# A change to a kernel

A Trainium2 kernel in Tile. Each change is traced through the code before it is run; then its result is given, and at the end why.

## The inputs

From the reference program:

~~~python
D_MODEL = 1024
BATCH = 1
SEQ = 512
DEPTH = 1
EPS = 1e-6
CONV_WIDTH = D_MODEL
CONV_K = 3
GDN_HEADS = 8
GDN_DK = 128
GDN_DV = 128
GDN_CONV_K = 4
GDN_CHUNK = 64
GDN_QK = GDN_HEADS * GDN_DK
GDN_VW = GDN_HEADS * GDN_DV
D_FF = 256 * ((8 * D_MODEL // 3 + 255) // 256)
FFN_CONV_K = 3
IN_SPLITS = (CONV_WIDTH, CONV_WIDTH, CONV_WIDTH, GDN_QK, GDN_QK, GDN_VW, GDN_VW, GDN_HEADS, GDN_HEADS, D_MODEL, D_MODEL)
IN_WIDTH = sum(IN_SPLITS)
kernel_name = "hybrid_shortconv_gdn_gated_merge_convffn"
_drawn_inputs = setup_inputs
def setup_inputs(seed: int = 0) -> dict:
    key = jax.random.key(seed)
    ks = jax.random.split(key, 16)
    f32 = jnp.float32
    nrm = lambda k, shape, scale: jax.random.normal(k, shape, f32) * scale
    x = jax.random.normal(ks[0], (BATCH, SEQ, D_MODEL), f32)
    norm_mix_g = 1.0 + nrm(ks[1], (DEPTH, D_MODEL), 0.02)
    w_in = nrm(ks[2], (DEPTH, D_MODEL, IN_WIDTH), D_MODEL ** -0.5)
    conv_a_w = nrm(ks[3], (DEPTH, CONV_K, CONV_WIDTH), CONV_K ** -0.5)
    gdn_conv_w = nrm(ks[4], (DEPTH, GDN_CONV_K, 2 * GDN_QK + GDN_VW), GDN_CONV_K ** -0.5)
    gdn_A_log = jnp.log(jax.random.uniform(ks[5], (DEPTH, GDN_HEADS), f32, 1.0, 16.0))
    dt = jnp.exp(jax.random.uniform(ks[6], (DEPTH, GDN_HEADS), f32, np.log(1e-3), np.log(1e-1)))
    gdn_dt_bias = dt + jnp.log(-jnp.expm1(-dt))
    gdn_norm_g = 1.0 + nrm(ks[7], (DEPTH, GDN_DV), 0.02)
    w_a_out = nrm(ks[8], (DEPTH, CONV_WIDTH, D_MODEL), CONV_WIDTH ** -0.5)
    w_b_out = nrm(ks[9], (DEPTH, GDN_VW, D_MODEL), GDN_VW ** -0.5)
    w_o = nrm(ks[10], (DEPTH, D_MODEL, D_MODEL), D_MODEL ** -0.5)
    norm_ffn_g = 1.0 + nrm(ks[11], (DEPTH, D_MODEL), 0.02)
    w_up = nrm(ks[12], (DEPTH, D_MODEL, 2 * D_FF), D_MODEL ** -0.5)
    ffn_conv_w = nrm(ks[13], (DEPTH, FFN_CONV_K, 2 * D_FF), FFN_CONV_K ** -0.5)
    w_down = nrm(ks[14], (DEPTH, D_FF, D_MODEL), D_FF ** -0.5)
    norm_final_g = 1.0 + nrm(ks[15], (D_MODEL,), 0.02)
    return {"x": x, "norm_mix_g": norm_mix_g, "w_in": w_in, "conv_a_w": conv_a_w,
            "gdn_conv_w": gdn_conv_w, "gdn_A_log": gdn_A_log, "gdn_dt_bias": gdn_dt_bias,
            "gdn_norm_g": gdn_norm_g, "w_a_out": w_a_out, "w_b_out": w_b_out, "w_o": w_o,
            "norm_ffn_g": norm_ffn_g, "w_up": w_up, "ffn_conv_w": ffn_conv_w, "w_down": w_down,
            "norm_final_g": norm_final_g}
def setup_inputs(seed=0):
    import zlib
    import numpy as np
    out = dict(_drawn_inputs(seed))
    spreads = {}
    factors = {'gdn_norm_g': 8.0, 'norm_ffn_g': 4.185, 'norm_final_g': 2.856}
    for name, (base, spread) in spreads.items():
        noise = np.random.default_rng([zlib.crc32(name.encode()), seed]).standard_normal(out[name].shape)
        drawn = base * np.exp(spread * noise) if base else spread * noise
        out[name] = __import__('jax').numpy.asarray(drawn.astype(out[name].dtype))
    for name, factor in factors.items():
        out[name] = (out[name] * factor).astype(out[name].dtype)
    return out
~~~

## The kernel

This version passes the check below. Parts that the changes do not touch are left out, as marked.

~~~python
from collections import deque
from contextlib import ExitStack
import concourse.bass as bass
import concourse.tile as tile
from concourse import mybir
from concourse.masks import make_identity
from concourse._compat import with_exitstack
F32 = mybir.dt.float32
F32R = mybir.dt.float32r
AF = mybir.ActivationFunctionType
ALU = mybir.AluOpType
PSUM = bass.MemoryType.PSUM
DRAM = bass.MemoryType.DRAM
P = 128
S = 512
NT = S // P
D = 1024
ND = D // P
H = 8
DFF = 2816
NF = DFF // P
NA = NF - ND
EPS = 1e-6
C_BG, C_CG, C_XV, C_Q, C_K, C_V, C_Z, C_GA, C_GB = range(0, 36, 4)
GW = 256
Y_V, Y_T, Y_G, Y_N, Y_E, SLAB = 4, 17, 16, 3, 4, 4
Y_F = (5,4,4,2)
WARM = 3
WQ = 11
class Task:
    def __init__(self, gen):
        self.gen, self.done, self.mark = gen, False, 0
    def step(self):
        if not self.done:
            got = next(self.gen, self)
            if got is self:
                self.done = True
            elif got is not None:
                self.mark = got
    def until(self, mark):
        while not self.done and self.mark < mark:
            self.step()
    def finish(self):
        while not self.done:
            self.step()
@with_exitstack
def layer_kernel(ctx, tc, x, norm_mix_g, w_in, w_ab, conv_a_w, gdn_conv_w, gdn_A_log, gdn_dt_bias,
                 gdn_norm_g, w_a_out, w_b_out, w_o, norm_ffn_g, w_up, ffn_conv_w, w_down,
                 norm_final_g, out):
    nc = tc.nc
    pe, act, dve, pool = nc.tensor, nc.scalar, nc.vector, nc.gpsimd
    x2 = x[0]
    out2 = out[0]
    ps = ctx.enter_context(tc.tile_pool(name="ps", bufs=8, space=PSUM))
    dram = ctx.enter_context(tc.tile_pool(name="dram", bufs=1, space=DRAM))
    const = ctx.enter_context(tc.tile_pool(name="const", bufs=1))
    wp = ctx.enter_context(tc.tile_pool(name="wp", bufs=2))
    cnt = [0]
    def nm(s):
        cnt[0] += 1
        return f"{s}{cnt[0]}"
    def bank():
        return ps.tile([P, 512], F32, tag="ps", name=nm("ps"))
    chains, mids, backs, evacs, splits, sums_of = (deque() for _ in range(6))
    nmm = [0]
    def advance(queue, n):
        while n and queue:
            queue[0].step()
            if queue[0].done:
                queue.popleft()
            else:
                n -= 1
    def tick():
        advance(backs, 1)
        advance(mids, 1)
        advance(chains, 1)
        advance(evacs, 2)
        advance(splits, 1)
        advance(sums_of, 1)
    def drain(queue):
        while queue:
            advance(queue, 1)
    def mm(o, a, b, start, stop, free=False):
        pe.matmul(o, lhsT=a, rhs=b, start=start, stop=stop, skip_group_check=free)
        nmm[0] += o.shape[-1]
        if nmm[0] >= SLAB * S:
            nmm[0] -= SLAB * S
            tick()
    KO = (0, 2, 4, 6, 1, 3, 5, 7)
    def mm3(o, pairs, first=True, free=False):
        n = len(pairs)
        for i, (ah, al, bh, bl) in enumerate(pairs):
            mm(o, ah, bl, first and i == 0, False, free)
            mm(o, al, bh, False, False, free)
        for i, (ah, al, bh, bl) in enumerate(pairs):
            mm(o, ah, bh, False, i == n - 1, free)
    class Block:
        def __init__(self, src, quarter=(4, P)):
            self.src, self.quarter = src, quarter
            self.raw, self.ready = None, False
            self.wh, self.wl = {}, {}
        def load(self):
            if self.raw is not None:
                return
            self.raw = wp.tile([P, 4, *self.quarter], F32, tag="raw", bufs=2, name=nm("raw"))
            nc.sync.dma_start(out=self.raw, in_=self.src())
        def part(self, name, src):
            wh = self.wh[name] = wp.tile([P, *self.quarter], F32R, tag="wh", bufs=WQ, name=nm("wh"))
            wl = self.wl[name] = wp.tile([P, *self.quarter], F32R, tag="wl", bufs=WQ, name=nm("wl"))
            act.copy(out=wh, in_=src)
            dve.tensor_tensor(out=wl, in0=src, in1=wh.bitcast(F32), op=ALU.subtract)
        def split(self):
            if self.ready:
                return
            self.ready = True
            for q in range(4):
                self.part(q, self.raw[:, q])
                yield
    class SumBlock(Block):
        def split(self):
# ... lines 121 to 124 left out
            def to(q, a, b, op):
                dve.tensor_tensor(out=r[q], in0=a, in1=b, op=op)
# ... lines 127 to 144 left out
            yield
    def run_jobs(jobs):
        jobs[1][0].load()
        for i, (block, use) in enumerate(jobs):
            Task(block.split()).finish()
            drain(splits)
            if i + 1 < len(jobs):
                splits.append(Task(jobs[i + 1][0].split()))
            if i + 2 < len(jobs):
                jobs[i + 2][0].load()
            use(block.wh, block.wl)
    def piece(w, j, k):
        hk = k // (ND // 2)
        return w[(0, 1)[hk] if j == 0 else (3, 2)[hk]][:, k % (ND // 2)]
    def products(o, wh, wl, j, x_, lo=0, hi=S, order=KO):
        mm3(o[:, lo:hi], [(piece(wh, j, k), piece(wl, j, k), x_[0][:, k, lo:hi], x_[1][:, k, lo:hi])
                          for k in order])
    def col_job(w, i, xs, consume, pre=None):
        def use(wh, wl):
            if pre:
                pre()
            x_ = xs() if callable(xs) else xs
            for j in range(GW // P):
                o = bank()
                products(o, wh, wl, j, x_)
                evacs.append(Task(consume(j, o)))
        return Block(lambda: w[i]), use
# ... lines 172 to 178 left out
        def to(i, dst, a, c):
            dve.tensor_tensor(out=dst, in0=a, in1=c, op=ALU.subtract)
            yield
            act.copy(out=ts[0][:, i], in_=dst)
            dve.tensor_tensor(out=ts[1][:, i], in0=dst, in1=ts[0][:, i].bitcast(F32), op=ALU.subtract)
            yield
            yield
# ... lines 186 to 189 left out
    def sum_job(w, i, xs, sums, consume, place, pre=None):
        def use(wh, wl):
            if pre:
                pre()
            drain(sums_of)
            x_, ts = xs() if callable(xs) else xs, sums()
            A, B, C = bank(), bank(), bank()
            L, R = slice(0, HS), slice(HS, S)
            dst = place()
            u, v = scratch("u"), scratch("v")
            def times(o, form, b, first):
                mm3(o, [(wh[form][:, k], wl[form][:, k], b[0][:, k], b[1][:, k]) for k in range(ND // 2)],
                    first, not first)
            def quarter(K, T):
                return [x_[e][:, K * 4:K * 4 + 4, T * HS:T * HS + HS] for e in range(2)]
            def t(i_):
                return [ts[e][:, i_] for e in range(2)]
            def s12():
                act.copy(out=u[:, L], in_=A[:, L])
                dve.tensor_tensor(out=u[:, R], in0=A[:, R], in1=u[:, L], op=ALU.add)
                yield
            def s43():
                dve.tensor_tensor(out=v.rearrange("p (t c) -> p t c", t=2),
                                  in0=B.rearrange("p (t c) -> p t c", t=2),
                                  in1=u[:, R].unsqueeze(1).broadcast_to([P, 2, HS]), op=ALU.add)
                yield
            def outs():
                dve.tensor_tensor(out=dst[:, HS:HS + S], in0=C, in1=v, op=ALU.add)
                yield
                dve.tensor_tensor(out=dst[:, HS + S:], in0=B[:, L], in1=v[:, R], op=ALU.add)
                yield
            def last():
                act.copy(out=dst[:, L], in_=A[:, L])
                yield
                for j in range(2):
                    yield from consume(j, dst[:, j * S:(j + 1) * S])
# ... lines 226 to 240 left out
    def split(dst, idx, src):
        act.copy(out=dst[0][:, idx], in_=src)
        dve.tensor_tensor(out=dst[1][:, idx], in0=src, in1=dst[0][:, idx].bitcast(F32), op=ALU.subtract)
    def conv(dst, src, wcol, taps):
        act.activation(out=dst, in_=src, func=AF.Copy, scale=wcol(taps - 1))
        for j in range(taps - 2, -1, -1):
            sh = taps - 1 - j
            dve.scalar_tensor_tensor(out=dst[:, sh:], in0=src[:, :S - sh], scalar=wcol(j),
                                     in1=dst[:, sh:], op0=ALU.mult, op1=ALU.add)
            yield
    ident = const.tile([P, P], F32, name="ident")
    make_identity(nc, ident)
    nhalf = const.tile([P, 8], F32, name="nhalf")
    pool.memset(nhalf, -0.5)
    phalf = const.tile([P, 8], F32, name="phalf")
    pool.memset(phalf, 0.5)
    wA = const.tile([P, P], F32, name="wA")
    wF = const.tile([P, 133], F32, name="wF")
    room = {}
    def scratch(tag):
        return room["pool"].tile([P, S], F32, tag=tag, bufs=2, name=nm(tag))
    def pair_out():
        return room["pool"].tile([P, 2 * S], F32, tag="o", bufs=room.get("o", 3), name=nm("o"))
    p1 = ExitStack()
    hp = p1.enter_context(tc.tile_pool(name="hp", bufs=1))
    hT = [hp.tile([P, ND, S], F32R, tag=f"h{i}", name=f"hT{i}") for i in range(2)]
    yb = hp.tile([P, ND, S], F32, name="yb")
    p2 = ExitStack()
    gs = p2.enter_context(tc.tile_pool(name="gs", bufs=1))
    small = lambda n: gs.tile([P, 32], F32, name=n)
    beta, negG, neG, eG, kdv, eGl = (small(n) for n in ("beta", "negG", "neG", "eG", "kdv", "eGl"))
    gtd = dram.tile([32, P], F32, name="gtd")
    ucd = [dram.tile([4, 8, 32, 32], F32, name=f"ucd{p}") for p in range(4)]
    tbd = [dram.tile([4, 8, 32, 32], F32, name=f"tbd{p}") for p in range(4)]
    k_block = Block(lambda: w_in[C_K])
    HS = S // 2
    def ab_products(o, lo, hi):
        for i in (0, 1):
            for k in KO:
                mm(o[0:32, lo:hi], ab2[:, k, :], hT[i][:, k, lo:hi], i == 0 and k == KO[0],
                   i == 1 and k == KO[-1])
    def ab_split():
        raw = ab_raw
        act.copy(out=ab2[:, :, 0:16], in_=raw)
        dve.tensor_tensor(out=ab2[:, :, 16:32], in0=raw, in1=ab2[:, :, 0:16].bitcast(F32), op=ALU.subtract)
    TTf = gs.tile([P, 8, P], F32, name="TTf")
    T64 = gs.tile([64, 8, 64], F32, name="T64")
    triu = gs.tile([P, P], F32, name="triu")
    ones = gs.tile([P, P], F32, name="ones")
    full = gs.tile([P, P], F32, name="mfull")
    mask16 = gs.tile([P, 32], F32, name="mask16")
    nlow = gs.tile([64, 16, 16], F32, name="nlow")
# ... lines 293 to 314 left out
    with tc.tile_pool(name="st1", bufs=1) as st1:
        rt = st1.tile([P, NT], F32, name="rt")
        ab2 = gs.tile([P, ND, 32], F32R, name="ab2")
        warm = st1.tile([P, S], F32, name="warm")
        dve.memset(warm, 0.0)
        act.activation(out=rt[:, 0:1], in_=nhalf[:, 0:1], func=AF.Exp)
        xts = []
        halves = [slice(0, D), slice(0, D // 2), slice(D // 2, D)]
        def load_x(t):
            xt = st1.tile([P, D], F32, tag="xt", bufs=4, name=nm("xt"))
            for sl in halves[:1] if t > 1 else halves[1:]:
                nc.sync.dma_start(out=xt[:, sl], in_=x2[t * P:(t + 1) * P, sl])
            xts.append(xt)
        load_x(0)
        load_x(1)
        wr = st1.tile([P, P], F32, name="wr")
# ... lines 331 to 333 left out
        ab_raw = st1.tile([P, ND, 16], F32, name="ab_raw")
# ... lines 335 to 338 left out
        dtb = gs.tile([P, H], F32, name="dtb")
        nc.sync.dma_start(out=dtb, in_=gdn_dt_bias[0].partition_broadcast(P))
        alg = gs.tile([P, H], F32, name="alg")
        nc.sync.dma_start(out=alg, in_=gdn_A_log[0].partition_broadcast(P))
        fr = ffn_conv_w.rearrange("o j (c p) -> (o j c) p", p=P)
        wr2 = st1.tile([66, P], F32, name="wr2")
        nc.sync.dma_start(out=wr2, in_=fr[0:66])
        wr3 = st1.tile([67, P], F32, name="wr3")
# ... lines 347 to 352 left out
        sst = st1.tile([P, 2 * NT], F32, name="sst")
        xrs = {}
        def norm_x(t):
            sq = st1.tile([P, D], F32, tag="sq", bufs=2, name=nm("sq"))
            parts = halves[:1] if t > 1 else halves[1:]
            for i, sl in enumerate(parts):
                acc = sst[:, 2 * t + i:2 * t + i + 1]
                act.activation(out=sq[:, sl], in_=xts[t][:, sl], func=AF.Square, accum_out=acc)
                if i:
                    dve.scalar_tensor_tensor(out=rt[:, t:t + 1], in0=acc, scalar=1.0 / D, in1=rt[:, t:t + 1],
                                             op0=ALU.mult, op1=ALU.add)
                else:
                    dve.tensor_scalar(rt[:, t:t + 1], acc, 1.0 / D, EPS, op0=ALU.mult, op1=ALU.add)
            pool.tensor_tensor(out=rt[:, t:t + 1], in0=rt[:, t:t + 1], in1=nhalf[:, 0:1], op=ALU.pow)
        def scale_x(t):
            xr = xrs[t] = st1.tile([P, D], F32, tag="xr", bufs=2, name=nm("xr"))
            for sl in halves[:1] if t > 1 else halves[1:]:
                dve.tensor_scalar(xr[:, sl], xts[t][:, sl], rt[:, t:t + 1], None, op0=ALU.mult)
        def turn_x(t, bs):
            for k in range(ND):
                c = (k % 2) * HS + (t % 2) * P
                pe.transpose(out=bs[k // 2][:, c:c + P], in_=xrs[t][:, k * P:(k + 1) * P], identity=ident)
        def out_x(lo, bs):
            for ks in ((0, 2, 4, 6), (1, 3, 5, 7)):
                for lw in range(2):
                    for k in ks:
                        g = wA[:, 120 + k:121 + k]
                        src = bs[k // 2][:, (k % 2) * HS:(k % 2 + 1) * HS]
                        hh = hT[0][:, k, lo:lo + HS]
                        if lw == 0:
                            act.activation(out=hh, in_=src, func=AF.Copy, scale=g)
                        else:
                            dve.scalar_tensor_tensor(out=hT[1][:, k, lo:lo + HS], in0=src, scalar=g,
                                                     in1=hh.bitcast(F32), op0=ALU.mult, op1=ALU.subtract)
        bs = [bank() for _ in range(ND // 2)]
        with tc.manual_schedule(engines={mybir.EngineType.DVE, mybir.EngineType.Activation, mybir.EngineType.Pool}):
            pe.transpose(out=po[:, 0:P], in_=wr, identity=ident)
            norm_x(0)
# ... lines 391 to 423 left out
    gd = p2.enter_context(tc.tile_pool(name="gd", bufs=1))
    def hn(ap):
        return ap.rearrange("p (h n) -> p h n", n=NT)
    def prep(pr):
        Dm = gd.tile([P, 8, P], F32, tag="Dm", name=nm("Dm"))
        nc.sync.dma_start(out=Dm, in_=gtd[8 * pr:8 * pr + 8, :].partition_broadcast(P))
        pool.affine_select(out=Dm, in_=Dm, compare_op=ALU.is_ge, fill=-1e30, base=0,
                           pattern=[[0, 8], [1, P]], channel_multiplier=-1)
        Dms[pr] = Dm
    def exps(pr):
        Dm = Dms[pr]
        for f in range(8):
            tc.keep_in_program_order(
                act.activation(out=Dm[:, f, :], in_=Dm[:, f, :], func=AF.Exp,
                               bias=negG[:, 8 * pr + f:8 * pr + f + 1]))
    Dms = {}
    def gates_chain(o):
        abT = gd.tile([P, S], F32, tag="cv", bufs=3, name="abT")[0:32]
# ... lines 442 to 447 left out
        abv = gd.tile([P, 16, NT], F32, name="abv")
        dve.tensor_copy(out=abv, in_=ab4[:, 16:32])
        dve.tensor_tensor(out=abv, in0=abv, in1=ab4[:, 0:16], op=ALU.add)
        T = lambda n: gd.tile([P, 32], F32, tag=n, name=nm(n))
        u, t, z, q, g = T("u"), T("t"), T("z"), T("q"), T("g")
        dve.tensor_tensor(out=hn(u), in0=abv[:, 0:8, :], in1=dtb.unsqueeze(2).broadcast_to([P, H, NT]), op=ALU.add)
        tc.keep_in_program_order(act.activation(out=hn(beta), in_=abv[:, 8:16, :], func=AF.Exp, scale=-1.0))
        tc.keep_in_program_order(act.activation(out=alg, in_=alg, func=AF.Exp))
        dve.tensor_scalar(t, u, -1.0, None, op0=ALU.mult)
        dve.tensor_tensor(out=t, in0=t, in1=u, op=ALU.min)
        tc.keep_in_program_order(act.activation(out=t, in_=t, func=AF.Exp))
        yield
        pool.tensor_scalar(beta, beta, 1.0, None, op0=ALU.add)
# ... lines 461 to 486 left out
        dve.tensor_tensor(out=kdv, in0=Gl, in1=G, op=ALU.subtract)
        act.activation(out=kdv, in_=kdv, func=AF.Exp)
        act.activation(out=eGl, in_=Gl, func=AF.Exp)
        act.activation(out=eG, in_=G, func=AF.Exp)
        dve.tensor_scalar(neG, eG, -1.0, None, op0=ALU.mult)
        yield
        o4 = bank()
        pe.transpose(out=o4[0:32, 0:P], in_=G, identity=ident)
        GT = gd.tile([32, P], F32, name="GT")
# ... lines 496 to 498 left out
    def use_ab():
        ab_products(o_ab, HS, S)
        chains.append(Task(gates_chain(o_ab)))
    def bc(ap, n):
        return ap.unsqueeze(2).broadcast_to([P, ap.shape[1], n])
    def flat(ap):
        return ap.rearrange("p f c -> p (f c)")
    VREAD, SCANNED = 1, 2
    def tl(n, b=1, shape=(P, 8, P)):
        return gd.tile(list(shape), F32, tag=n, bufs=b, name=nm(n))
    def turn(src):
        o = bank()
        for n in range(NT):
            pe.transpose(out=o[:, n * P:(n + 1) * P], in_=src[:, n * P:(n + 1) * P], identity=ident)
        return o, o.rearrange("p (n d) -> p n d", d=P)
    def front(pr, st):
# ... lines 515 to 519 left out
        Dm = Dms.pop(pr)
        ssk = tl("ssk", 2, (P, 8))
        kn = tl("kn", 2)
        junk = tl("junk", 1, (P, P))
        ap_, sk = tl("ap", 2, (P, 8)), tl("sk", 2, (P, 8))
        U, A = tl("U", 2), tl("A", 2)
        for h in range(2):
            o, ov = turn(kq[:, h, 0, :])
            yield
            for n in range(NT):
                act.activation(out=junk, in_=ov[:, n, :], func=AF.Square, accum_out=ssk[:, 4 * h + n:4 * h + n + 1])
            dve.tensor_tensor(out=kn[:, 4 * h:4 * h + 4], in0=ov,
                              in1=bc(kdv[:, c0 + 4 * h:c0 + 4 * h + 4], P), op=ALU.mult)
# ... lines 533 to 552 left out
        UB = tl("UB", 1, (64, 16, 16))
        TB = tl("TB", 1, (64, 16, 16))
        half = lambda d, e: d.rearrange("q f (e r) (g c) -> e g (q f) r c", e=2, g=2)[e, e]
        um = tl("um", 2, (P, 8, 32))
        for q in range(4):
            sl = slice(32 * q, 32 * q + 32)
# ... lines 559 to 567 left out
        yield
        vs, ssq = tl("vs", 2), tl("ssq", 2, (P, 8))
        for h in range(2):
            o, ov = turn(kq[:, h, 1, :])
            yield
            for n in range(NT):
                act.activation(out=junk, in_=ov[:, n, :], func=AF.Square, accum_out=ssq[:, 4 * h + n:4 * h + n + 1])
        for _ in range(Y_V):
            yield
# ... lines 577 to 584 left out
        dve.memset(TB.rearrange("p i j -> p (i j)")[:, ::17], 1.0)
        sub = tl("sub", 1, (64, 64))
        for j in range(1, 15):
            m = 15 - j
# ... lines 589 to 597 left out
            nc.sync.dma_start(out=half(tbd[pr], e), in_=TB[32 * e:32 * e + 32])
        if pr:
            mtask[pr - 1].finish()
        T = tl("T", 2, (P, 8, 32))
        for q in range(4):
            nc.sync.dma_start(out=T[32 * q:32 * q + 32], in_=tbd[pr][q].rearrange("f r c -> r f c"))
        mtask[pr] = Task(mid(pr, U, um, T, (pr, st, kn, A, ap_, vs, ssq)))
        mids.append(mtask[pr])
    def mid(pr, U, um, T, rest):
        for _ in range(Y_T):
            yield
        TT = tl("TT", 2, (P, 8, 32))
        dve.transpose(out=flat(TT), in_=flat(T))
        yield
        yield
        o = bank()
        for f in range(8):
            for q in range(4):
                sl = slice(32 * q, 32 * q + 32)
                pe.matmul(o[sl, 32 * f:32 * f + 32], lhsT=um[sl, f, :], rhs=T[sl, f, :], start=True, stop=True)
        Y = tl("Y", 2, (P, 8, 32))
        act.copy(out=flat(Y), in_=o[:, 0:256])
        yield
        yield
        o = bank()
        for f in range(8):
            for q in range(4):
                sl = slice(32 * q, 32 * q + 32)
                pe.matmul(o[sl, 32 * f:32 * f + 32], lhsT=TT[sl, f, :], rhs=Y[sl, f, :], start=True, stop=True)
        T2 = tl("T", 2, (P, 8, 32))
        dve.tensor_tensor(out=flat(T2), in0=flat(T), in1=o[:, 0:256], op=ALU.subtract)
        T = T2
        TT = tl("TT", 2, (P, 8, 32))
        dve.transpose(out=flat(TT), in_=flat(T))
        reach(pr - 1, SCANNED)
        for q in range(4):
            sl = slice(32 * q, 32 * q + 32)
            if q < 2:
                act.copy(out=T64[sl, :, sl], in_=T[sl])
        for q in (2, 3, 0, 1):
            sl = slice(32 * q, 32 * q + 32)
            pool.tensor_copy(out=TTf[sl, :, sl], in_=TT[sl])
        yield
        yield
        s0, s1 = slice(0, 32), slice(32, 64)
        qa = [slice(64 * b, 64 * b + 32) for b in range(2)]
        qb = [slice(64 * b + 32, 64 * b + 64) for b in range(2)]
        o = bank()
        for f in range(8):
            for b in range(2):
                pe.matmul(o[qb[b], 32 * f:32 * f + 32], lhsT=U[qa[b], f, qb[b]], rhs=T[qa[b], f, :],
                          start=True, stop=True)
        Y = tl("Y", 2, (P, 8, 32))
        for b in range(2):
            act.copy(out=flat(Y[qb[b]]), in_=o[qb[b], 0:256])
        yield
        yield
        o1, o2 = bank(), bank()
        for f in range(8):
            fs = slice(32 * f, 32 * f + 32)
            for b in range(2):
                pe.matmul(o1[qa[b], fs], lhsT=Y[qb[b], f, :], rhs=TT[qb[b], f, :], start=True, stop=True)
        for f in range(8):
            fs = slice(32 * f, 32 * f + 32)
            pe.matmul(o2[s1, fs], lhsT=TT[s1, f, :], rhs=Y[s1, f, :], start=True, stop=True)
        v32 = lambda a: a.rearrange("p (f c) -> p f c", c=32)
        act.activation(out=T64[s1, :, s0], in_=v32(o2[s1, 0:256]), func=AF.Copy, scale=-1.0)
        for b in (1, 0):
            act.activation(out=TTf[qa[b], :, qb[b]], in_=v32(o1[qa[b], 0:256]), func=AF.Copy, scale=-1.0)
        yield
        yield
        Y64 = tl("Y64", 1, (P, 8, 64))
        lo, hi = slice(0, 64), slice(64, 128)
        o = bank()
        for f in range(8):
            pe.matmul(o[hi, 64 * f:64 * f + 64], lhsT=U[lo, f, hi], rhs=T64[:, f, :], start=True, stop=True)
        act.copy(out=flat(Y64[hi]), in_=o[hi, :])
        yield
        yield
        o1 = bank()
        for f in range(8):
            pe.matmul(o1[lo, 64 * f:64 * f + 64], lhsT=Y64[hi, f, :], rhs=TTf[hi, f, hi], start=True, stop=True)
        act.activation(out=TTf[lo, :, hi], in_=o1[lo, :].rearrange("p (f c) -> p f c", c=64),
                       func=AF.Copy, scale=-1.0)
        ctask[pr] = Task(back(*rest))
        backs.append(ctask[pr])
    def back(pr, st, kn, A, ap_, vs, ssq):
        kq = st["kq"]
        c0 = 8 * pr
        col = lambda a, f: a[:, c0 + f:c0 + f + 1]
        junk = tl("junk", 1, (P, P))
        on = vs
        sso = tl("sso", 2, (P, 8))
        St = [None, None]
        for n in range(NT):
            sl = slice(n * P, (n + 1) * P)
            rs = []
            for h in range(2):
                f = h * 4 + n
                if n == 0:
                    rs.append(vs[:, f, :])
                    continue
                o = bank()
                pe.matmul(o[:, 0:P], lhsT=kq[:, h, 0, sl], rhs=St[h], start=True, stop=True)
                pe.matmul(o[:, P:2 * P], lhsT=kq[:, h, 1, sl], rhs=St[h], start=True, stop=True)
                r = tl("r", 4, (P, P))
                dve.scalar_tensor_tensor(out=r, in0=o[:, 0:P], scalar=col(neG, f), in1=vs[:, f, :],
                                         op0=ALU.mult, op1=ALU.add)
                act.activation(out=on[:, f, :], in_=o[:, P:2 * P], func=AF.Copy, scale=col(eG, f))
                rs.append(r)
            if n:
                yield
            vns = []
            for h in range(2):
                f = h * 4 + n
                o = bank()
                pe.matmul(o[:, 0:P], lhsT=TTf[:, f, :], rhs=rs[h], start=True, stop=True)
                vn = tl("vn", 4, (P, P))
                dve.tensor_scalar(vn, o[:, 0:P], ap_[:, f:f + 1], None, op0=ALU.mult)
                vns.append(vn)
            yield
            if n < NT - 1:
                for h in range(2):
                    f = h * 4 + n
                    o2 = bank()
                    pe.matmul(o2[:, 0:P], lhsT=kn[:, f, :], rhs=vns[h], start=True, stop=True)
                    S2 = tl("S", 4, (P, P))
                    if n == 0:
                        dve.tensor_copy(out=S2, in_=o2[:, 0:P])
                    else:
                        dve.scalar_tensor_tensor(out=S2, in0=St[h], scalar=col(eGl, f), in1=o2[:, 0:P],
                                                 op0=ALU.mult, op1=ALU.add)
                    St[h] = S2
            for h in range(2):
                f = h * 4 + n
                o = bank()
                pe.matmul(o[:, 0:P], lhsT=A[:, f, :], rhs=vns[h], start=True, stop=True)
                if n == 0:
                    act.copy(out=on[:, f, :], in_=o[:, 0:P])
                else:
                    dve.tensor_tensor(out=on[:, f, :], in0=on[:, f, :], in1=o[:, 0:P], op=ALU.add)
                act.activation(out=junk, in_=on[:, f, :], func=AF.Square, accum_out=sso[:, f:f + 1])
            yield
        yield SCANNED
        fac = tl("fac", 2, (P, 8))
        dve.tensor_scalar(ssq, ssq, EPS, EPS * P, op0=ALU.add, op1=ALU.mult)
        dve.scalar_tensor_tensor(out=fac, in0=sso, scalar=1.0 / P, in1=ssq, op0=ALU.mult, op1=ALU.add)
        pool.tensor_tensor(out=fac, in0=fac, in1=nhalf, op=ALU.pow)
        for _ in range(Y_N):
            yield
        while "z" not in st:
            yield
        for h in range(2):
            for n in range(NT):
                f = h * 4 + n
                dve.tensor_scalar(on[:, f, :], on[:, f, :], fac[:, f:f + 1], None, op0=ALU.mult)
            yield
            yield
            o, ov = turn(on[:, 4 * h:4 * h + 4].rearrange("p n d -> p (n d)"))
            yo = yb[:, 2 * pr + h, :]
            dve.scalar_tensor_tensor(out=yo, in0=o, scalar=ng, in1=yo, op0=ALU.mult, op1=ALU.mult)
    ctask, ftask, mtask = {}, {}, {}
    def reach(p, mark):
        if p < 0:
            return
        if p not in ctask:
            ftask[p].finish()
            mtask[p].finish()
        for e in range(p):
            ctask[e].finish()
        ctask[p].until(mark)
    def pair_jobs(pr):
        st = {}
        def qkv(which, j, o):
            c = gd.tile([P, S], F32, tag="cv", bufs=3, name=nm("cv"))
            yield from conv(c, o, gdn_w(which * 8 + 2 * pr + j), 4)
            if which == 1 and j == 0:
                reach(pr - 2, 99)
                st["kq"] = gd.tile([P, 2, 2, S], F32, tag="kq", bufs=2, name=nm("kq"))
                st["kqs"] = hp.tile([P, 2, 2, 2, S], F32R, tag="s", name=nm("kqs"))
            if which == 2 and j == 0:
                if pr:
                    ftask[pr - 1].until(VREAD)
                st["vT"] = gd.tile([P, 2, S], F32, tag="vT", name=nm("vT"))
            dst = (lambda: st["kq"][:, j, 1, :], lambda: st["kq"][:, j, 0, :], lambda: st["vT"][:, j, :])[which]()
            act.activation(out=dst, in_=c, func=AF.Silu)
            yield
            if which < 2:
                hi, lo = (st["kqs"][:, i, j, 1 - which, :] for i in range(2))
                act.copy(out=hi, in_=dst)
                dve.tensor_tensor(out=lo, in0=dst, in1=hi.bitcast(F32), op=ALU.subtract)
                yield
            if which == 2 and j == 1:
                st["v"] = True
            if which == 0 and j == 1:
                ftask[pr] = Task(front(pr, st))
                chains.append(ftask[pr])
        def zc(j, o):
            act.activation(out=yb[:, 2 * pr + j, :], in_=o, func=AF.Silu)
            if j == 1:
                st["z"] = True
            yield
        def first_k(wh, wl):
            use_ab()
            for j in range(2):
                products(o_k[j], wh, wl, j, hT, HS, S)
                evacs.append(Task(qkv(1, j, o_k[j])))
        return [(k_block, first_k) if pr == 0 else col_job(w_in, C_K + pr, hT, lambda j, o: qkv(1, j, o)),
                col_job(w_in, C_Q + pr, hT, lambda j, o: qkv(0, j, o)),
                col_job(w_in, C_V + pr, hT, lambda j, o: qkv(2, j, o)),
                col_job(w_in, C_Z + pr, hT, zc)]
    jobs = []
    for p in range(4):
        jobs += pair_jobs(p)
    jobs.insert(14, jobs.pop(11))
    sgb = []
    def gb_use(g):
        def c(j, o):
            if not sgb:
                sgb.append(hp.tile([P, ND, S], F32, tag="s", name="sgb"))
            act.activation(out=sgb[0][:, 2 * g + j, :], in_=o, func=AF.Sigmoid)
            yield
        return c
    for g in range(4):
        jobs.append(col_job(w_in, C_GB + g, hT, gb_use(g)))
    p3 = ExitStack()
    st = {}
    held = {}
    def open_conv():
        drain(evacs)
        drain(chains)
        drain(mids)
        drain(backs)
        p2.close()
        sc = st["sc"] = p3.enter_context(tc.tile_pool(name="sc", bufs=1, side="right"))
        st["ts"] = [sc.tile([P, 4, 4, HS], F32R, tag=f"t{i}", name=f"ts{i}") for i in range(2)]
        st["ya"] = sc.tile([P, ND, S], F32, name="ya")
        room["pool"] = sc
        sums_of.append(Task(activation_sums(hT, st["ts"], sc.tile([P, ND, S], F32, tag="mixa", name="xf"))))
    def open_mix():
        st["mixa"] = st["sc"].tile([P, ND, S], F32, tag="mixa", name="mixa")
    def tmp(tag, bufs=2):
        return st["sc"].tile([P, S], F32, tag=tag, bufs=bufs, name=nm(tag))
    def cg_c(g):
        def c(j, o):
            if j == 0:
                held[g] = pair_out()
            act.copy(out=held[g][:, j * S:(j + 1) * S], in_=o)
            yield
        return c
    def cg_place(g):
        def p():
            held[g] = pair_out()
            return held[g]
        return p
    def nothing(j, o):
        return
        yield
    def xv_c(g):
        def c(j, o):
            m = 2 * g + j
            u = held[g][:, j * S:(j + 1) * S]
            dve.tensor_tensor(out=u, in0=o, in1=u, op=ALU.mult)
            c_ = tmp("c", 4)
            yield from conv(c_, u, ca_w(m), 3)
            held["c", m] = c_
        return c
    def bg_c(g):
        def c(j, o):
            m = 2 * g + j
            dve.tensor_tensor(out=st["ya"][:, m, :], in0=o, in1=held.pop(("c", m)), op=ALU.mult)
            yield
        return c
    hsums = lambda: st["ts"]
    for g in range(4):
        if g == 0:
            jobs += [col_job(w_in, C_CG + g, hT, cg_c(g), open_conv),
                     col_job(w_in, C_XV + g, hT, xv_c(g)),
                     col_job(w_in, C_BG + g, hT, bg_c(g))]
        else:
            jobs += [sum_job(w_in, C_CG + g, hT, hsums, nothing, cg_place(g)),
                     sum_job(w_in, C_XV + g, hT, hsums, xv_c(g), pair_out) if g == 3 else
                     col_job(w_in, C_XV + g, hT, xv_c(g)),
                     sum_job(w_in, C_BG + g, hT, hsums, bg_c(g), pair_out)]
    def ga_c(g):
        def c(j, o):
            act.activation(out=st["mixa"][:, 2 * g + j, :], in_=o, func=AF.Sigmoid)
            yield
        return c
    def ga_place(g):
        return lambda: st["mixa"][:, 2 * g:2 * g + 2, :].rearrange("p k n -> p (k n)")
    def wa_c(g):
        def c(j, o):
            m = 2 * g + j
            dve.tensor_tensor(out=st["mixa"][:, m, :], in0=o, in1=st["mixa"][:, m, :], op=ALU.mult)
            yield
        return c
    def split_ya():
        st["yas"] = [st["sc"].tile([P, ND, S], F32R, tag=f"t{i}", name=f"yas{i}") for i in range(2)]
        for k in range(ND):
            split(st["yas"], k, st["ya"][:, k, :])
            yield
    def split_yb():
        st["yb"] = [hp.tile([P, ND, S], F32R, tag=f"h{i}", name=f"yb{i}") for i in range(2)]
        for k in range(ND):
            split(st["yb"], k, yb[:, k, :])
            yield
    def start_split_ya():
        drain(evacs)
        splits.append(Task(split_ya()))
    def start_split_yb():
        drain(splits)
        drain(evacs)
        evacs.append(Task(split_yb()))
    for g in range(4):
        if g < 3:
            jobs.append(sum_job(w_in, C_GA + g, hT, hsums, ga_c(g), ga_place(g), open_mix if g == 0 else None))
        else:
            jobs.append(col_job(w_in, C_GA + g, hT, ga_c(g), start_split_ya))
    for g in range(4):
        jobs.append(col_job(w_a_out, g, lambda: st["yas"], wa_c(g), start_split_yb if g == 0 else None))
    def wb_c(g):
        def c(j, o):
            m = 2 * g + j
            if m == 0:
                st["mix"] = [st["sc"].tile([P, ND, S], F32R, tag=f"t{i}", name=f"mix{i}") for i in range(2)]
            t = tmp("t")
            dve.tensor_tensor(out=t, in0=o, in1=sgb[0][:, m, :], op=ALU.mult)
            dve.tensor_tensor(out=t, in0=t, in1=st["mixa"][:, m, :], op=ALU.add)
            yield
            split(st["mix"], m, t)
            yield
        return c
    for g in range(4):
        jobs.append(col_job(w_b_out, g, lambda: st["yb"], wb_c(g), (lambda: drain(evacs)) if g == 0 else None))
    def row_jobs(w, nk, xs, finish, pre, early, each=None):
        ng_ = nk // 2
        acc = []
        ws = {}
        def part(g, t):
            ts_ = slice(t * P, (t + 1) * P)
            x_ = xs(g)
            wh, wl = ws[g]
            for hf in range(2):
                for kk in range(2):
                    k = 2 * g + kk
                    xh, xl = x_[0][:, kk, ts_], x_[1][:, kk, ts_]
                    q = 2 * kk + hf
                    mm(acc[t][hf], xl, wh[q], k == 0, False)
                    mm(acc[t][hf], xh, wl[q], False, False)
                    mm(acc[t][hf], xh, wh[q], False, k == nk - 1)
        def use(g, wh, wl):
            ws[g] = (wh, wl)
            if g == 0:
                pre()
                acc.extend([bank() for _ in range(2)] for _ in range(NT))
            if each and g < ng_ - 1:
                each(g)
            if g < ng_ - 2:
                for t in range(NT):
                    part(g, t)
            elif g == ng_ - 2:
                if early:
                    part(g, NT - 1)
                part(g, 0)
            else:
                for t in range(NT):
                    if 0 < t and not (early and t == NT - 1):
                        part(g - 1, t)
                    part(g, t)
                    finish(t, acc[t])
        return [(Block(lambda g=g: w[g].rearrange("p k (h n) -> p (k h) n", h=2), (512,)), (lambda wh, wl, g=g: use(g, wh, wl))) for g in range(ng_)]
    p7 = ExitStack()
    fins = []
    def open_o():
        drain(evacs)
        p1.close()
        fp = ctx.enter_context(tc.tile_pool(name="fp", bufs=1))
        st["x1"] = fp.tile([P, NT, D], F32, name="x1")
        st["h2"] = [fp.tile([P, ND, S], F32R, name=f"h2{i}") for i in range(2)]
        s7 = st["s7"] = p7.enter_context(tc.tile_pool(name="s7", bufs=2))
        gff = st["gff"] = s7.tile([P, D], F32, name="gff", bufs=1)
        nc.sync.dma_start(out=gff, in_=norm_ffn_g[0].partition_broadcast(P))
        for t in range(NT):
            nc.sync.dma_start(out=st["x1"][:, t, :], in_=x2[t * P:(t + 1) * P, :])
    def fin1(t, acc):
        s7, x1, h2 = st["s7"], st["x1"], st["h2"]
        ss = s7.tile([P, 2], F32, tag="ss", name=nm("ss"))
        hn_ = s7.tile([P, D], F32, tag="hn", name=nm("hn"))
        for hf in range(2):
            sl = slice(hf * 512, (hf + 1) * 512)
            dve.tensor_tensor(out=x1[:, t, sl], in0=x1[:, t, sl], in1=acc[hf], op=ALU.add)
            act.activation(out=hn_[:, sl], in_=x1[:, t, sl], func=AF.Square, accum_out=ss[:, hf:hf + 1])
        r = s7.tile([P, 1], F32, tag="r", name=nm("r"))
        dve.tensor_tensor(out=r, in0=ss[:, 0:1], in1=ss[:, 1:2], op=ALU.add)
# ... lines 993 to 1012 left out
        fins.append(Task(later()))
        chains.append(fins[-1])
    jobs += row_jobs(w_o, ND, lambda g: [e[:, 2 * g:2 * g + 2] for e in st["mix"]], fin1, open_o, True)
    gates = {}
    def open_up():
        p7.close()
        p3.close()
        up = st["up"] = ctx.enter_context(tc.tile_pool(name="up", bufs=1, side="right"))
        cvp = st["cvp"] = ctx.enter_context(tc.tile_pool(name="cvp", bufs=2))
        room["pool"], room["o"] = cvp, 2
        st["ts"] = [up.tile([P, 4, 4, HS], F32R, tag=f"t{i}", name=f"us{i}") for i in range(2)]
        st["aT"] = [up.tile([P, NA, S], F32, name="aTa")]
        xf = up.tile([P, ND, S], F32, tag="late", name="xf2")
        st["gfn"] = cvp.tile([P, D], F32, name="gfn", bufs=1)
        nc.sync.dma_start(out=st["gfn"], in_=norm_final_g.partition_broadcast(P))
        return xf
    def ffn(m):
        if m < NA:
            return st["aT"][0][:, m, :]
        if len(st["aT"]) == 1:
            st["aT"].append(st["up"].tile([P, NF - NA, S], F32, tag="late", name="aTb"))
        return st["aT"][1][:, m - NA, :]
    def split_ffn(k):
        if "as" not in st:
            st["as"] = [st["up"].tile([P, 8, S], F32R, tag=f"t{i}", name=f"as{i}") for i in range(2)]
        split(st["as"], k % 8, ffn(k))
    def gate_c(g):
        def c(j, o):
            m = 2 * g + j
            t = st["cvp"].tile([P, S], F32, tag="g", bufs=4, name=nm("g"))
            yield from conv(t, o, ff_w(m), 3)
            act.activation(out=t, in_=t, func=AF.Silu)
            gates[m] = t
            yield
        return c
    def val_c(g):
        def c(j, o):
            m = 2 * g + j
            t = st["cvp"].tile([P, S], F32, tag="v", bufs=2, name=nm("v"))
            yield from conv(t, o, ff_w(NF + m), 3)
            dve.tensor_tensor(out=ffn(m), in0=t, in1=gates.pop(m), op=ALU.mult)
            yield
        return c
    first = []
    def first_gate(wh, wl):
        first.append((wh, wl))
    def first_val(wh, wl):
        first.append((wh, wl))
        h2 = st["h2"]
        os_ = [[bank(), bank()], [bank(), bank()]]
        for lo in (0, HS):
            for f in fins[lo // P:lo // P + 2]:
                f.finish()
            if lo:
                xf = open_up()
            for i, (wh, wl) in enumerate(first):
                for j in range(2):
                    products(os_[i][j], wh, wl, j, h2, lo, lo + HS, range(ND))
                    if lo:
                        evacs.append(Task((gate_c, val_c)[i](0)(j, os_[i][j])))
        sums_of.append(Task(activation_sums(h2, st["ts"], xf)))
    for g in range(NF // 2):
        def up_job(i, c, plain):
            if plain:
                return col_job(w_up, i, lambda: st["h2"], c)
            return sum_job(w_up, i, lambda: st["h2"], hsums, c, pair_out)
        gj = up_job(g, gate_c(g), g < 2 or g == NF // 2 - 1)
        vj = up_job(NF // 2 + g, val_c(g), True)
        jobs += [(gj[0], first_gate), (vj[0], first_val)] if g == 0 else [gj, vj]
    def fin2(t, acc):
        cvp, x1 = st["cvp"], st["x1"]
        ss = cvp.tile([P, 2], F32, tag="ss", name=nm("ss"))
        y = pair_out()
        r = cvp.tile([P, 1], F32, tag="r", name=nm("r"))
        halves = [slice(hf * 512, (hf + 1) * 512) for hf in range(2)]
        for hf, sl in enumerate(halves):
            dve.tensor_tensor(out=x1[:, t, sl], in0=x1[:, t, sl], in1=acc[hf], op=ALU.add)
            act.activation(out=acc[hf], in_=x1[:, t, sl], func=AF.Square, accum_out=ss[:, hf:hf + 1])
            dve.tensor_tensor(out=y[:, sl], in0=x1[:, t, sl], in1=st["gfn"][:, sl], op=ALU.mult)
            if hf == 0:
                dve.tensor_scalar(r, ss[:, 0:1], 1.0 / D, EPS, op0=ALU.mult, op1=ALU.add)
        dve.scalar_tensor_tensor(out=r, in0=ss[:, 1:2], scalar=1.0 / D, in1=r, op0=ALU.mult, op1=ALU.add)
        pool.tensor_tensor(out=r, in0=r, in1=nhalf[:, 0:1], op=ALU.pow)
        dve.tensor_scalar(y[:, halves[0]], y[:, halves[0]], r, None, op0=ALU.mult)
        act.activation(out=y[:, halves[1]], in_=y[:, halves[1]], func=AF.Copy, scale=r)
        for sl in halves:
            nc.sync.dma_start(out=out2[t * P:(t + 1) * P, sl], in_=y[:, sl])
    def ahead(g):
        for kk in range(2):
            split_ffn(2 * g + kk)
            yield
    def open_down():
        drain(evacs)
        Task(ahead(0)).finish()
    def down_x(g):
        return [e[:, 2 * g % 8:2 * g % 8 + 2] for e in st["as"]]
    jobs += row_jobs(w_down, NF, down_x, fin2, open_down, False, lambda g: splits.append(Task(ahead(g + 1))))
    run_jobs(jobs)
    drain(chains)
_INS = ['x', 'norm_mix_g', 'w_in', 'w_ab', 'conv_a_w', 'gdn_conv_w', 'gdn_A_log', 'gdn_dt_bias', 'gdn_norm_g',
        'w_a_out', 'w_b_out', 'w_o', 'norm_ffn_g', 'w_up', 'ffn_conv_w', 'w_down', 'norm_final_g']
_OUTS = [((1, 512, 1024), 'float32')]
def laid_out(inputs):
    import numpy as np
    def cols(w):
        b = w.reshape(ND, P, -1, 2, P).transpose(2, 1, 3, 0, 4)
        b = np.concatenate([b[:, :, 0], np.roll(b[:, :, 1], ND // 2, axis=2)], axis=2)
        return np.ascontiguousarray(b.reshape(-1, P, 2 * ND, P))
    def rows(w):
        return np.ascontiguousarray(w.reshape(-1, 2, P, D).transpose(0, 2, 1, 3))
    a = {k: np.asarray(v) for k, v in inputs.items()}
    w = a["w_in"][0]
    a["w_in"] = cols(np.concatenate([w[:, :7168], w[:, 7184:]], axis=1))
    a["w_ab"] = np.ascontiguousarray(w[:, 7168:7184].reshape(ND, P, 16).transpose(1, 0, 2))
    for n in ("w_a_out", "w_b_out", "w_up"):
        a[n] = cols(a[n][0])
    for n in ("w_o", "w_down"):
        a[n] = rows(a[n][0])
    return a
def kernel(**inputs):
    import numpy as _np
    import concourse.bacc as _bacc
    import concourse.tile as _tile
    from concourse import mybir as _mybir
    from concourse.bass_utils import run_bass_kernel_spmd as _run
    inputs = laid_out(inputs)
    nc = _bacc.Bacc("TRN2", target_bir_lowering=False, num_devices=1, dynamic_dma_scratch_size=1024)
    arrays, args = {}, []
    for name in _INS:
        a = _np.ascontiguousarray(inputs[name])
        arrays[f"in_{name}_dram"] = a
        args.append(nc.dram_tensor(f"in_{name}_dram", a.shape, _mybir.dt.from_np(a.dtype), kind="ExternalInput").ap())
    for i, (shape, dtype) in enumerate(_OUTS):
        dt = _mybir.dt.from_np(_np.dtype(dtype))
        args.append(nc.dram_tensor(f"out_{i}_dram", shape, dt, kind="ExternalOutput").ap())
    with _tile.TileContext(nc) as tc:
        layer_kernel(tc, *args)
    r = _run(nc, [arrays], core_ids=[0])
    got = tuple(r.results[0][f"out_{i}_dram"] for i in range(len(_OUTS)))
    return got[0]
~~~

## The check

Each version is built for the chip and then run in the instruction-level simulator with its race detector on. The run must end, and the outputs must be finite and agree with the reference within bounds. A version can fail by a data race, a semaphore race, a deadlock, NaN or inf, wrong values, a read of memory that it has not written, or a refusal by the build. The simulator fills memory that was never written with NaN and refuses most reads of bytes that still belong to an earlier tile. Tile gives a tile its slot at its first write; tiles of one tag take their slots in the order in which the code first writes them, while other ready work may be reordered; a deadlock over slots is found when the kernel is built.

## Change 1, to the kernel above

~~~diff
--- before.py
+++ after.py
@@ -1107,8 +1107,9 @@
     def down_x(g):
         return [e[:, 2 * g % 8:2 * g % 8 + 2] for e in st["as"]]
     jobs += row_jobs(w_down, NF, down_x, fin2, open_down, False, lambda g: splits.append(Task(ahead(g + 1))))
-    run_jobs(jobs)
-    drain(chains)
+    with tc.manual_schedule(engines={mybir.EngineType.Activation}):
+        run_jobs(jobs)
+        drain(chains)
 _INS = ['x', 'norm_mix_g', 'w_in', 'w_ab', 'conv_a_w', 'gdn_conv_w', 'gdn_A_log', 'gdn_dt_bias', 'gdn_norm_g',
         'w_a_out', 'w_b_out', 'w_o', 'norm_ffn_g', 'w_up', 'ffn_conv_w', 'w_down', 'norm_final_g']
 _OUTS = [((1, 512, 1024), 'float32')]
~~~

### Trace

1. The only hunk moves `run_jobs(jobs)` and `drain(chains)` under `tc.manual_schedule(engines={mybir.EngineType.Activation})`. No tile, tag, shape, index or operand changes. It alters which instruction the Activation queue may take next, for every job after the opening stage. The matmul, Vector, Pool and DMA instructions keep free scheduling.

2. Is the construct legal? The opening stage already uses `tc.manual_schedule(engines={...DVE, ...Activation, ...Pool})` around instructions of the same kinds. The existing `tc.keep_in_program_order(act.activation(...))` asks for the same order that the new block imposes. Nothing printed makes the call a refusal.

3. Could values or races change? Dependencies and semaphores still come from the recorded accesses, and every access is unchanged. ScalarE runs its queue as a strict FIFO, so a fixed order only removes freedom. The open question is slots: an in-order Activation queue can stop at a first write whose slot is held by a tile that a later Activation instruction must still touch.

4. Criterion: if each tag has at most `bufs` live tiles at every point of the written order, all waits point backwards and no cycle exists. Otherwise the reordering of Activation was needed.

5. Tag `raw`, 2 slots: `Task(block.split()).finish()` for job i precedes `jobs[i + 2][0].load()`, so blocks i+1 and i+2 are the two live tiles. This holds on the first trip, mid-run and at the end.

6. Tag `wh`, 11 slots: a plain block writes 4 parts. SumBlock's parts are left out. If there are 7, each form costs 4 × 3 × 256 = 3072 columns and a tick comes every 2048. A fifth part of the next block at tick 5 then finds 10240 columns done, three forms finished. That leaves room.

7. Banks, 8 slots: column jobs hold the current bank and one or two awaiting `evacs`. `mid` and `back` read each bank before their next yield; `front` holds one turned bank over a yield. Row jobs take all 8 only after `drain(evacs)`, and `fin1` reads a pair before `later` runs. No excess is visible.

8. Tags `kq`, `kn`, `U`, `A`, `vs`, 2 slots each: `reach(pr - 2, 99)` finishes the older `back` before pair pr writes `kq`, and `front(pr)` starts after that. These are closed by that call.

9. Tag `junk`, 1 slot: `front` does `junk = tl("junk", 1, (P, P))`, and `back` does the same. In `front`, Activation writes it with the k squares (`ov[:, n, :]` after `turn(kq[:, h, 0, :])`), and again, many yields later, with the q squares into `ssq`. It is one tile spanning both. In `back`, every n writes its own tile by `act.activation(out=junk, in_=on[:, f, :], func=AF.Square, ...)`, over about eleven steps.

10. Can `back(pr-1)` fall between the two square groups of `front(pr)`? `tick` advances `backs`, `mids` and `chains` once each, so they interleave. A column job is 2 × 8 × 3 × 512 = 24576 columns, 12 ticks; a pair is about 48. `mid` takes `Y_T` = 17 plus about 12 yields before `back` begins. With a `front` of about 30 steps, `back(pr-1)` begins near tick 59 after `front(pr-1)` began, that is about 11 ticks into `front(pr)`. The yields between the two square groups are partly left out, so the overlap is likely but not proved.

11. What follows if it overlaps? With `front`'s tile first, `back`'s first Square waits for the slot, freed only after the q squares. Those stand later on the same Activation queue, now fixed. Neither moves. The opposite order fails the same way. Before the change, Activation could take the q squares first, since `sso` is needed only after `SCANNED`. No line orders the two users: `reach(pr - 1, SCANNED)` sits in `mid(pr)`, after all of `front(pr)`.

12. Does a forced finish help? For pair 3, K follows V2 directly because of `jobs.insert(14, jobs.pop(11))`, so `reach(1, 99)` runs `back(1)` to its end about 17 ticks after `front(2)` could start. It may land inside the `junk` span too.

13. Tag `hn`, 2 slots, in `fin1`: the squares for t = 3 come about 15 ticks after t = 0 and need the `later` of t = 1 finished. `later` is left out, so this stays a second, weaker suspicion.

14. Weighing: values and races are untouched. The likeliest fault is a cycle over the single `junk` slot, found at build, with `hn` behind it. A pass remains possible if the hidden yields keep the square groups apart. The forecast is a deadlock.

Verdict before the run: it deadlocks (chance of passing: 35 in 100).

### Result

The version deadlocked.

~~~text
DeadlockException: Deadlock detected!
Tile raw265_1705 (needed by I-1706, InstDMACopy from kernel.py::106) is waiting for a slot of tag 'raw' of pool 'wp' (bufs=2); all of that tag's slots are held by raw157_1193, raw215_1481.
Tile junk188_1374 (needed by I-1409, InstActivation from kernel.py::739) is waiting for a slot of tag 'junk' of pool 'gd' (bufs=1); all of that tag's slots are held by junk172_1283.
Tile ps229_1523 (needed by I-1524, InstMatmult from kernel.py::701) is waiting for a slot of tag 'ps' of pool 'ps' (bufs=8); all of that tag's slots are held by ps183_1326, ps200_1410, ps202_1428, ps204_1434, ps216_1483, ps221_1496, ps222_1500, ps225_1506.
Tile Dm358_2264 (needed by I-2265, InstDMACopy from kernel.py::429) is waiting for a slot of tag 'Dm' of pool 'gd' (bufs=1); all of that tag's slots are held by Dm214_1476.
If the tiles on a line above must be live at the same time, raise bufs= for their tag or give some of them another tag.
  line 1149, in kernel: with _tile.TileContext(nc) as tc:
~~~

## Trying a fix

Steps 9 to 11 found it: I-1409, the Square in `back`, waits for junk188_1374 while `front` holds junk172_1283, whose remaining squares stand behind it on Activation. The `raw`, `ps` and `Dm` lines are likely followers. Each square needs its own tile; the patch also mends `hn` and `wh`.

~~~diff
--- before.py
+++ after.py
@@ -521,5 +521,4 @@
         ssk = tl("ssk", 2, (P, 8))
         kn = tl("kn", 2)
-        junk = tl("junk", 1, (P, P))
         ap_, sk = tl("ap", 2, (P, 8)), tl("sk", 2, (P, 8))
         U, A = tl("U", 2), tl("A", 2)
@@ -528,4 +527,5 @@
             yield
             for n in range(NT):
+                junk = tl("junk", 1, (P, P))
                 act.activation(out=junk, in_=ov[:, n, :], func=AF.Square, accum_out=ssk[:, 4 * h + n:4 * h + n + 1])
             dve.tensor_tensor(out=kn[:, 4 * h:4 * h + 4], in0=ov,
@@ -572,4 +572,5 @@
             yield
             for n in range(NT):
+                junk = tl("junk", 1, (P, P))
                 act.activation(out=junk, in_=ov[:, n, :], func=AF.Square, accum_out=ssq[:, 4 * h + n:4 * h + n + 1])
         for _ in range(Y_V):
@@ -686,5 +687,4 @@
         c0 = 8 * pr
         col = lambda a, f: a[:, c0 + f:c0 + f + 1]
-        junk = tl("junk", 1, (P, P))
         on = vs
         sso = tl("sso", 2, (P, 8))
@@ -737,4 +737,5 @@
                 else:
                     dve.tensor_tensor(out=on[:, f, :], in0=on[:, f, :], in1=o[:, 0:P], op=ALU.add)
+                junk = tl("junk", 1, (P, P))
                 act.activation(out=junk, in_=on[:, f, :], func=AF.Square, accum_out=sso[:, f:f + 1])
             yield
@@ -988,5 +989,5 @@
             sl = slice(hf * 512, (hf + 1) * 512)
             dve.tensor_tensor(out=x1[:, t, sl], in0=x1[:, t, sl], in1=acc[hf], op=ALU.add)
-            act.activation(out=hn_[:, sl], in_=x1[:, t, sl], func=AF.Square, accum_out=ss[:, hf:hf + 1])
+            act.activation(out=acc[hf], in_=x1[:, t, sl], func=AF.Square, accum_out=ss[:, hf:hf + 1])
         r = s7.tile([P, 1], F32, tag="r", name=nm("r"))
         dve.tensor_tensor(out=r, in0=ss[:, 0:1], in1=ss[:, 1:2], op=ALU.add)
@@ -1062,5 +1063,5 @@
         os_ = [[bank(), bank()], [bank(), bank()]]
         for lo in (0, HS):
-            for f in fins[lo // P:lo // P + 2]:
+            for f in fins:
                 f.finish()
             if lo:
~~~

One `junk` slot now suffices, with no added space. `fin1` squares into `acc[hf]`, as `fin2` does, so they need no `hn` slot. In `first_val`, 4 + 4 + 4 `wh` tiles exceed 11 before the second half; finishing all `fins` first puts their Activation work ahead of the twelfth copy. Left-out uses of `junk`, `hn_` or `kqs` could still close a cycle, so a pass is likely but not sure. Chance of passing: 66 in 100.

The patched version passed the check.

The run confirms the `junk` cure in the simulator only; the patched version was not run on a chip. Each square gets a tile of its own and Activation keeps its order. "Each square needs its own tile" is too strong: another tag for `back` would end the sharing. The `hn` and `fins` hunks, untested alone, rest partly on a guess at the left-out `later`, and the run does not show that either was needed; the latter writes the work of the last two `fins` ahead of the first half.

## Why change 1 failed

The rule rests on the stated slot behaviour: a slot is free only after the last use of its tile, so on an engine held to written order, where all of the tag's slots are held, the use that frees one must not stand behind the next tile's first write. In the kernel before the change the lines were the same; Activation was free to run the holder's remaining squares first.

On a chip. The build stops while the instructions are being ordered, so no program exists and nothing reaches a chip.

On a chip. The build stops while the instructions are being ordered, so no program exists and nothing reaches a chip.

The trace in hindsight. The forecast was right, and by the right cause; steps 9 to 11 decided it. Step 10's overlap was an estimate, "likely but not proved", because yields of `front` are left out; the result settles that such an overlap occurs. Step 6 guessed seven parts for SumBlock, whose lines are left out, and passed over `first_val`, where three plain blocks ask for 12 `wh` tiles of 11 slots. Whether that would have closed a cycle is unsettled: the patched version keeps 11 slots but also finishes all `fins` earlier. Step 4's last sentence is too strong: in written order the patched version still asks for a twelfth `wh` tile of 11 slots, in the last `w_o` job (two `w_o` blocks and the first gate block) and in `first_val`, and it passes with Activation in order. An excess closes a cycle where freeing the slot needs Activation work that stands behind the waiting write; here matmuls free it, and they are not held to written order. Step 7 saw no excess of banks; `ps` is listed with all its slots held, likely because Activation stopped. Step 13's `hn` suspicion is unsettled too: the message has no such line, and the patched version takes the squares out of that tag.

To carry over. When an engine is put into written order, go through each tag whose slots can all be held, and check that no first write that the engine must wait for needs a slot whose last use stands behind that wait on the engine, or needs work that does. Generators that are stepped alternately and share a tag are the first place to look.
